# A change to a kernel

A Trainium2 kernel in Tile. Each change is traced through the code before it is run; then its result is given, and at the end why.

## The inputs

From the reference program:

~~~python
D_MODEL = 1024
BATCH = 1
SEQ = 512
DEPTH = 2
HEAD_DIM = 64
CONV_CH = 256
CONV_WIDTH = 3
HGRN_HEADS = 4
HGRN_DK = 64
HGRN_DV = 64
HGRN_QK = HGRN_HEADS * HGRN_DK
HGRN_WIDTH = HGRN_HEADS * HGRN_DV
CHUNK = 64
FOX_HEADS = 8
FOX_WIDTH = FOX_HEADS * HEAD_DIM
Q_BLOCK = 128
MIX_WIDTH = CONV_CH + HGRN_WIDTH + FOX_WIDTH
MIX_IN_SIZES = (CONV_CH, CONV_CH, CONV_CH,
                HGRN_QK, HGRN_QK, HGRN_WIDTH, HGRN_WIDTH,
                FOX_WIDTH, FOX_WIDTH, FOX_WIDTH, FOX_HEADS)
MIX_IN = sum(MIX_IN_SIZES)
D_FF = 2816
EPS = 1e-6
MASK_VALUE = -1e30
kernel_name = "hybrid_parallel_conv_hgrn2_fox_macaron"
_drawn_inputs = setup_inputs
def setup_inputs(seed: int = 0) -> dict:
    key = jax.random.key(seed)
    ks = jax.random.split(key, 17)
    nrm = jax.random.normal
    f32 = jnp.float32
    return {
        "x": nrm(ks[0], (BATCH, SEQ, D_MODEL), f32),
        "ffn1_norm": 1.0 + 0.02 * nrm(ks[1], (DEPTH, D_MODEL), f32),
        "ffn1_w_in": nrm(ks[2], (DEPTH, D_MODEL, 2 * D_FF), f32) * D_MODEL ** -0.5,
        "ffn1_w_out": nrm(ks[3], (DEPTH, D_FF, D_MODEL), f32) * D_FF ** -0.5,
        "mix_norm": 1.0 + 0.02 * nrm(ks[4], (DEPTH, D_MODEL), f32),
        "w_mix_in": nrm(ks[5], (DEPTH, D_MODEL, MIX_IN), f32) * D_MODEL ** -0.5,
        "conv_w": nrm(ks[6], (DEPTH, CONV_WIDTH, CONV_CH), f32) * CONV_WIDTH ** -0.5,
        "hgrn_lb_logits": nrm(ks[7], (DEPTH, HGRN_QK), f32),
        "hgrn_out_gain": 1.0 + 0.02 * nrm(ks[8], (DEPTH, HGRN_DV), f32),
        "fox_q_gain": 1.0 + 0.02 * nrm(ks[9], (DEPTH, HEAD_DIM), f32),
        "fox_k_gain": 1.0 + 0.02 * nrm(ks[10], (DEPTH, HEAD_DIM), f32),
        "fox_f_bias": 2.0 + 0.5 * nrm(ks[11], (DEPTH, FOX_HEADS), f32),
        "w_mix_out": nrm(ks[12], (DEPTH, MIX_WIDTH, D_MODEL), f32) * MIX_WIDTH ** -0.5,
        "ffn2_norm": 1.0 + 0.02 * nrm(ks[13], (DEPTH, D_MODEL), f32),
        "ffn2_w_in": nrm(ks[14], (DEPTH, D_MODEL, 2 * D_FF), f32) * D_MODEL ** -0.5,
        "ffn2_w_out": nrm(ks[15], (DEPTH, D_FF, D_MODEL), f32) * D_FF ** -0.5,
    }
def setup_inputs(seed=0):
    import zlib
    import numpy as np
    out = dict(_drawn_inputs(seed))
    spreads = {}
    factors = {'ffn1_norm': 3.086,
     'hgrn_out_gain': 6.995,
     'fox_q_gain': 8.0,
     'fox_k_gain': 8.0,
     'ffn2_norm': 5.439}
    for name, (base, spread) in spreads.items():
        noise = np.random.default_rng([zlib.crc32(name.encode()), seed]).standard_normal(out[name].shape)
        drawn = base * np.exp(spread * noise) if base else spread * noise
        out[name] = __import__('jax').numpy.asarray(drawn.astype(out[name].dtype))
    for name, factor in factors.items():
        out[name] = (out[name] * factor).astype(out[name].dtype)
    return out
~~~

## The kernel

This version passes the check below. Parts that the changes do not touch are left out, as marked.

~~~python
from contextlib import ExitStack
import concourse.bass as bass
import concourse.tile as tile
from concourse import mybir
from concourse._compat import with_exitstack
from concourse.masks import make_identity
F32 = mybir.dt.float32
F32R = mybir.dt.float32r
BF16 = mybir.dt.bfloat16
U8 = mybir.dt.uint8
I32 = mybir.dt.int32
AF = mybir.ActivationFunctionType
ALU = mybir.AluOpType
AX = mybir.AxisListType
LNEXP = "natural_log_exp_and_others"
SILU = "silu_and_others"
NOSYNC = mybir.DependencyInfo(mybir.DependencyClass.NoSync, mybir.DependencyReason.DATA)
BANKS = {"mm": 3, "sc": 2, "pt": 2, "po": 1}
LOOK, LAG = 3, 1
P = 128
T = 512
D = 1024
DEPTH = 2
KD = D // P
FF = 2816
NFF = FF // P
CHUNKS = ((0, 8), (8, 8), (16, 6))
SKEW_HELD, SKEW_MOVING = 16, 48
EPS = 1e-6
CH = 64
NCH = T // CH
HD = 64
NH = 8
C_X, C_B, C_C, H_Q, H_F, H_I, H_G = (256 * i for i in range(7))
F_Q, F_K, F_V, F_F = 1792, 2304, 2816, 3328
class Trunk:
    def __init__(self, ctx, tc):
# ... lines 38 to 40 left out
        self.const = ctx.enter_context(tc.tile_pool(name="const", bufs=1))
        self.res = ctx.enter_context(tc.tile_pool(name="res", bufs=1))
        self.wp = ctx.enter_context(tc.tile_pool(name="wp", bufs=1))
        self.ps = ctx.enter_context(
            tc.tile_pool(name="ps", bufs=1, space=bass.MemoryType.PSUM)
        )
        self.ident = self.const.tile([P, P], F32, tag="ident", name="ident")
        make_identity(nc, self.ident)
        self.ones_mean = self.const.tile([P, P], F32, tag="ones_mean", name="ones_mean")
        nc.vector.memset(self.ones_mean, 1.0 / D)
        self.epsc = self.const.tile([P, 1], F32, tag="epsc", name="epsc")
        nc.vector.memset(self.epsc, EPS)
        self.xT = self.res.tile([P, KD, T], F32, tag="xT", name="xT")
# ... lines 54 to 58 left out
    def build_consts(self, scratch):
        nc = self.nc
        c = self.const
        self.ones_r = c.tile([1, P], F32, tag="ones_r", name="ones_r")
        nc.vector.memset(self.ones_r, 1.0)
        self.ones_blk = c.tile([P, P], F32, tag="ones_blk", name="ones_blk")
# ... lines 65 to 67 left out
        self.heads2 = c.tile([P, 2], F32, tag="heads2", name="heads2")
# ... lines 69 to 71 left out
        self.smask = c.tile([P, T], F32, tag="smask", name="smask")
        nc.vector.memset(self.smask, 1.0)
        nc.vector.memset(self.smask.rearrange("p (c t) -> p c t", t=CH)[:, :, 0:1], 0.0)
        self.identb = c.tile([P, P], BF16, tag="identb", name="identb")
        nc.vector.tensor_copy(self.identb, self.ident)
        self.utri = c.tile([P, T], F32R, tag="utri", name="utri")
        self.maskb = c.tile([P, P], BF16, tag="maskb", name="maskb")
        self.lmask = c.tile([P, 6, P], U8, tag="lmask", name="lmask")
# ... lines 80 to 90 left out
        nc.vector.tensor_copy(xf, x)
        later = scratch(F32)[:, :P]
        nc.vector.tensor_tensor(later, ftf, ptf, op=ALU.is_gt)
        a = scratch(F32)[:, :P]
        b = scratch(F32)[:, :P]
        for l in range(1, 7):
            nc.vector.tensor_scalar(a, xf, scalar1=float(2 ** (l - 1)), scalar2=None, op0=ALU.is_ge)
            nc.vector.tensor_scalar(b, xf, scalar1=float(2**l), scalar2=None, op0=ALU.is_lt)
            nc.vector.tensor_mul(a, a, b)
            nc.vector.tensor_mul(self.lmask[:, l - 1, :], a, later)
        nc.vector.tensor_scalar(self.maskb, later, scalar1=-1e30, scalar2=None, op0=ALU.mult)
        nc.vector.tensor_tensor(self.utri[:, :P], ftf, ptf, op=ALU.is_ge)
        of = scratch(F32)[:, P:]
        nc.vector.memset(of, 1.0)
        nc.vector.tensor_copy(self.utri[:, P:], of)
    def n(self, s):
        self.uid += 1
        return f"{s}_{self.uid}"
    def bank(self, tag):
        return self.ps.tile([P, T], F32, tag=tag, name=self.n(tag), bufs=BANKS[tag])
    def next4(self):
        self.ntog += 1
        return [self.bank(t) for t in (("mm", "mm", "mm", "po"), ("sc", "sc", "pt", "pt"))[self.ntog % 2]]
    def table(self, name):
        p = self.nc.scalar.preload_act_table_set(name)
        for user in self.tab_users:
            self.tc.add_manual_dep(p.ins, user, NOSYNC, reason="table order")
        self.tab_users = []
        self.tab = p.ins.name
    def act(self, out, in_, func, **kw):
        i = self.nc.scalar.activation(out, in_, func, **kw)
        if self.tab is not None:
            self.tc.add_manual_dep(i.ins, self.tab, NOSYNC, reason="table order")
        self.tab_users.append(i.ins.name)
    def follow(self, engine, i):
        if engine in self.chain:
            self.tc.add_manual_dep(i.ins, self.chain[engine], NOSYNC, reason="opening order")
        self.chain[engine] = i.ins.name
    def granule(self, parts, kk, ahead=True, skew=0):
        nc = self.nc
        c = sum(ap.shape[1] for ap in parts)
        st = self.wp.tile([P, 1024], F32, tag="st", name=self.n("st"), bufs=2)
        s3 = st[:, : kk * c].rearrange("p (k c) -> p k c", k=kk)
        at = 0
# ... lines 135 to 142 left out
    def parted(self, src, pieces=1, skew=0):
        nc = self.nc
        n = src.shape[1]
        hl = self.wp.tile([P, 2 * 1024 + 64], F32R, tag="hl", name=self.n("hl"), bufs=3)
        hh, ll = (hl[:, a + skew : a + skew + n] for a in (0, 1024))
        w = n // pieces
        for c in range(0, n, w):
            hi, lo = hh[:, c : c + w], ll[:, c : c + w]
            a = nc.scalar.copy(hi, src[:, c : c + w])
            b = nc.vector.tensor_sub(lo, src[:, c : c + w], hi)
            if pieces > 1:
                self.follow("a", a)
                self.follow("v", b)
        return hh, ll
    def mm3(self, acc, ah, al, bh, bl, first, last):
        nc = self.nc
        nc.tensor.matmul(acc, ah, bh, start=first, stop=False, skip_group_check=True)
        nc.tensor.matmul(acc, ah, bl, start=False, stop=False, skip_group_check=True)
        nc.tensor.matmul(acc, al, bh, start=False, stop=last, skip_group_check=True)
    def stream(self, *args, **kw):
        for _ in self.stream_steps(*args, **kw):
            pass
    def stream_steps(self, jobs, parts_of, act, nk, mid=None, pre=None):
        k = 0
        while k < nk:
# ... lines 168 to 180 left out
            for n, ((acc, cols, toks, *more), j) in enumerate(order):
                if pre is not None and n == len(order) // 2:
                    pre(k, True)
                if isinstance(mid, tuple) and (k, len(order) // 2) == (mid[0], n):
                    mid[1]()
# ... lines 186 to 194 left out
    def xact(self, k):
        return self.xh[k], self.xl[k]
    def begin_norm(self, gain_ap):
        nc = self.nc
        self.gain = self.const.tile([P, KD], F32, tag="gain", name=self.n("gain"), bufs=2)
        nc.sync.dma_start(self.gain, gain_ap.rearrange("(k p) -> p k", p=P))
        self.sqacc = None
    def norm_part(self, j, pool, xj=None, part=None):
# ... lines 203 to 205 left out
        if part != 1:
            x2 = self.res.tile([P, 2, T], F32R, tag=f"x{j}", name=self.n("x2"))
# ... lines 208 to 217 left out
        if j == 0:
            self.sqacc = self.res.tile([P, T], F32, tag="sqa", name=self.n("sqa"))
            nc.scalar.activation(self.sqacc, xj, AF.Square)
        else:
            sq = pool.tile([P, T], F32, tag=self.tt, name=self.n("sq"), bufs=self.tb)
            nc.scalar.activation(sq, xj, AF.Square)
            nc.vector.tensor_add(self.sqacc, self.sqacc, sq)
    def rsqrt(self, out, v, r, t):
        nc = self.nc
        nc.scalar.activation(t, r, AF.Square)
        nc.vector.scalar_tensor_tensor(out=t, in0=v, scalar=EPS, in1=t, op0=ALU.add, op1=ALU.mult)
        nc.vector.tensor_scalar(t, t, scalar1=-0.5, scalar2=1.5, op0=ALU.mult, op1=ALU.add)
        nc.vector.tensor_mul(out, r, t)
    def end_norm(self, bank, pool):
        nc = self.nc
        nc.tensor.matmul(bank, self.ones_mean, self.sqacc, start=True, stop=True)
        r = pool.tile([P, T], F32, tag=self.tt, name=self.n("nr"), bufs=self.tb)
        t = pool.tile([P, T], F32, tag=self.tt, name=self.n("nt"), bufs=self.tb)
        self.table(LNEXP)
        self.act(r, bank, AF.Ln, bias=self.epsc)
        self.act(r, r, AF.Exp, scale=-0.5)
        self.inv = self.res.tile([P, T], F32, tag="inv", name=self.n("inv"))
        self.rsqrt(self.inv, bank, r, t)
    def ffn(self, w_in, w_out, next_gain, covered, begin=None, out=None):
        nc = self.nc
        tc = self.tc
        with tc.tile_pool(name=self.n("ffn"), bufs=1) as fp:
# ... lines 245 to 247 left out
            for f0, nf in CHUNKS:
                self.hh = [
                    fp.tile([P, 2, T], F32R, tag=f"hh{q}", name=self.n("hh")) for q in range(nf // 2)
                ]
                self.hl = [
                    fp.tile([P, 2, T], F32R, tag=f"hl{q}", name=self.n("hl")) for q in range(nf // 2)
# ... lines 254 to 265 left out
                for dg in range(2):
                    banks = self.next4()
                    def parts(k, kk, dg=dg):
                        r = slice((f0 + k) * P, (f0 + k + kk) * P)
                        return [w_out[r, dg * 512 : (dg + 1) * 512]]
                    spans = [slice(c, c + P) for c in (0, 128, 256, 384)]
                    self.stream(
                        [
                            (bk, slice(0, T), c) if last else (bk, c, None)
                            for bk, c in zip(banks, spans)
                        ],
                        parts, lambda k: (self.hh[k // 2][:, k % 2, :], self.hl[k // 2][:, k % 2, :]), nf,
                    )
                    if last:
# ... lines 280 to 296 left out
    def cover(self, fp, w_in, covered, begin, then):
# ... lines 298 to 300 left out
        for f in range(0, covered, 2):
            banks = self.next4()
            def parts(k, kk, f=f):
                r = slice(k * P, (k + kk) * P)
                return [w_in[r, f * P : (f + 2) * P], w_in[r, FF + f * P : FF + (f + 2) * P]]
            opening = f == 0
            def norm():
                self.end_norm(self.bank("pt" if self.ntog % 2 == 0 else "po"), fp)
                self.xparts = self.halves_of_x(fp)
                for _ in range(2 if begin is not None else 7):
                    next(self.xparts)
            self.stream(
                [(bk, slice(c, c + P), None) for bk, c in zip(banks, (0, 256, 128, 384))],
                parts, self.xact, KD,
                (2, norm) if opening and begin is None else None,
                (lambda *a: self.open_x(x, gain, fp, *a)) if opening and begin else None,
            )
            if opening and begin is not None:
                nt = iter(["xh4", "xl4", "xh5", "xl5", "xh6", "xl6", "hh2", "hl2", "hh3", "hl3"])
                self.build_consts(lambda dt: fp.tile([P, T], dt, tag=next(nt), name=self.n("c")))
# ... lines 321 to 329 left out
            def finish(f=f, banks=banks):
                for i in range(2):
                    self.finish(fp, f, i, banks[2 * i], banks[2 * i + 1])
# ... lines 333 to 335 left out
    def finish(self, fp, f, i, pg, pu):
        nc = self.nc
        gi = fp.tile([P, T], F32, tag="g1", name=self.n("gi"), bufs=2)
        ui = fp.tile([P, T], F32, tag="u2", name=self.n("ui"), bufs=2)
        nc.vector.tensor_mul(gi, pg, self.inv)
        nc.vector.tensor_mul(ui, pu, self.inv)
        self.act(gi, gi, AF.Silu)
        nc.vector.tensor_mul(ui, gi, ui)
        hh, hl = self.hh[f // 2][:, i, :], self.hl[f // 2][:, i, :]
        nc.scalar.copy(hh, ui)
        nc.vector.tensor_sub(hl, ui, hh)
    def halves_of_x(self, fp):
        nc = self.nc
        H = T // 2
        xn = []
        for q in range(4):
            xq = fp.tile([P, 2, T], F32, tag=("hh2", "hl2", "hh3", "hl3")[q], name=self.n("xn"))
# ... lines 353 to 358 left out
            xn.append(xq)
        quarter = lambda a, b: [xn[2 * a + i][:, :, b * H : (b + 1) * H] for i in range(2)]
        both = lambda t: [t[:, 2 * i : 2 * i + 2, :] for i in range(2)]
        def minus(out, a, b):
            for o, u, v in zip(out, a, b):
                nc.vector.tensor_sub(o, u, v)
            return out
        self.xc = {}
        def part(name, src):
            c = len(self.xc)
            hi, lo = (
                fp.tile([P, 4, H], F32R, tag=f"x{w}{c}", name=self.n("xc")) for w in "hl"
            )
            for h, l, u in zip(both(hi), both(lo), src):
                nc.scalar.copy(h, u)
                nc.vector.tensor_sub(l, u, h)
            self.xc[name] = hi, lo
# ... lines 376 to 378 left out
        t1 = both(fp.tile([P, 4, H], F32, tag="S", name=self.n("T"), bufs=3))
# ... lines 380 to 386 left out
    def halved(self, fp, w_in, fa, fb, f0):
        nc = self.nc
        H = T // 2
        ORDER = ("P1", "P2", "P6", "P5", "P7", "P3", "P4")
        steps = [(f, p) for f in range(fa, fb, 2) for p in ORDER]
        raw, sums, parts = {}, {}, {}
        def load(f):
            for q in range(4):
                t = self.res.tile(
# ... lines 396 to 405 left out
        def combine(f, name):
            a11, a12, a21, a22 = (raw[f, q] for q in range(4))
            s = lambda i: sums[f, i]
            t = s(2) if name == 4 else fp.tile([P, 4, 2 * P], F32, tag="S", name=self.n("S"), bufs=3)
            a, b, op = {
                1: lambda: (a21, a22, ALU.add),
                2: lambda: (s(1), a11, ALU.subtract),
                3: lambda: (a11, a21, ALU.subtract),
                4: lambda: (a12, s(2), ALU.subtract),
            }[name]()
            nc.vector.tensor_tensor(t, a, b, op=op)
            sums[f, name] = t
        def prepare(f, p):
            a11, a12, a21, a22 = (raw[f, q] for q in range(4))
            if p in ("P7", "P3"):
                combine(f, 3 if p == "P7" else 4)
            src = {
                "P1": a11, "P2": a12, "P6": sums.get((f, 2)), "P5": sums.get((f, 1)),
                "P7": sums.get((f, 3)), "P3": sums.get((f, 4)), "P4": a22,
            }[p]
            hi, lo = self.parted(src.rearrange("p k c -> p (k c)"), skew=SKEW_HELD)
            parts[f, p] = [a.rearrange("p (k c) -> p k c", k=4) for a in (hi, lo)]
        def product(f, p, bank, first, last):
            hi, lo = parts.pop((f, p))
            xh, xl = self.xc[p]
            for i in range(2):
                acc, c = bank[:, i * H : (i + 1) * H], slice(i * P, (i + 1) * P)
                for k in range(4):
                    self.mm3(
                        acc, hi[:, k, c], lo[:, k, c], xh[:, k, :], xl[:, k, :],
                        first and i == 0 and k == 0, last and i == 1 and k == 3,
                    )
        tmp = lambda tag: fp.tile([P, T], F32, tag=tag, name=self.n(tag), bufs=2)
        LEAD = 2
# ... lines 440 to 443 left out
        for n, (f, p) in enumerate(steps):
# ... lines 445 to 454 left out
            if p == "P1":
                self.ntog += 1
                a, b, c = (
                    self.bank(t) for t in (("mm", "mm", "mm"), ("sc", "sc", "pt"))[self.ntog % 2]
                )
            product(
# ... lines 461 to 480 left out
            else:
                q = (f - f0) // 2
                pair = lambda t: t.rearrange("p (i t) -> p i t", i=2)
                y = fp.tile([P, 2, T], F32, tag="S", name=self.n("y"), bufs=3)
                nc.vector.tensor_mul(y[:, :, H:], pair(g2), pair(u2))
                nc.vector.tensor_mul(y[:, :, :H], pair(g1), pair(a))
                nc.scalar.copy(self.hh[q], y)
                nc.vector.tensor_sub(self.hl[q], y, self.hh[q])
            yield
    def lower_bounds(self, logits):
        nc = self.nc
        with self.tc.tile_pool(name="lbt", bufs=1) as tp:
            lg = tp.tile([P, DEPTH, 2], F32, tag="lg", name="lg")
            nc.sync.dma_start(lg, logits.rearrange("l (r p) -> p l r", p=P))
            m = tp.tile([P, 2], F32, tag="m", name="m")
# ... lines 496 to 498 left out
            e = tp.tile([P, DEPTH, 2], F32, tag="e", name="e")
# ... lines 500 to 502 left out
            s = tp.tile([P, 2], F32, tag="s", name="s")
# ... lines 504 to 509 left out
            self.lb = self.const.tile([P, DEPTH, 2], F32, tag="lb", name="lb")
            self.lb1 = self.const.tile([P, DEPTH, 2], F32, tag="lb1", name="lb1")
            cum = tp.tile([P, 2], F32, tag="cum", name="cum")
            nc.vector.tensor_copy(cum, e[:, 0, :])
            for l in range(DEPTH):
                if l:
                    nc.vector.tensor_add(cum, cum, e[:, l, :])
                d = tp.tile([P, 2], F32, tag="d", name="d", bufs=2)
# ... lines 518 to 525 left out
            one = tp.tile([P, DEPTH, 2], F32, tag="one", name="one")
# ... lines 527 to 534 left out
    def mix(self, l, w, w_out, conv_w, out_gain, q_gain, k_gain, f_bias, next_gain):
        nc, tc = self.nc, self.tc
        FM2 = [slice(0, P), slice(P, 2 * P)]
        TOK = [slice(c, c + P) for c in (0, 128, 256, 384)]
        with tc.tile_pool(name=self.n("mix"), bufs=1) as mp:
            col = lambda name, n: mp.tile([P, n], F32, tag=name, name=self.n(name))
            pair = lambda p, tag, dt=F32: [
                p.tile([P, T], dt, tag=f"{tag}{i}", name=self.n(tag)) for i in range(2)
# ... lines 543 to 546 left out
            og, qkg, fb, cw = col("og", 1), col("qkg", 1), col("fb", NH), col("cw", 6)
            as_col = lambda v: v.rearrange("(p o) -> p o", o=1)
            for h in range(2):
                nc.gpsimd.dma_start(og[64 * h : 64 * h + 64, :], as_col(out_gain))
# ... lines 551 to 558 left out
            def cols(*spans):
                return lambda k, kk: [w[k * P : (k + kk) * P, a : a + n] for a, n in spans]
            def features_steps(spans, banks, mid=None):
                bs = [self.bank(t) for t in banks]
                yield from self.stream_steps(
                    [(b, c, None) for b, c in zip(bs, FM2)], cols(*spans), self.xact, KD, mid
                )
                return bs
            def features(*args):
                g = features_steps(*args)
                while True:
                    try:
                        next(g)
                    except StopIteration as e:
                        return e.value
            def tokens(a, banks=("mm", "mm")):
                bs = [self.bank(t) for t in banks]
                jobs = []
                for i in range(4):
                    acc = bs[i // 2][:, 256 * (i % 2) : 256 * (i % 2) + 256]
                    jobs.append((acc, slice(0, 256), TOK[i]) + ((False,) if i % 2 else ()))
                yield from self.stream_steps(jobs, cols((a, 256)), self.xact, KD)
                return bs
            with tc.tile_pool(name=self.n("hg"), bufs=1) as hp:
                self.tt, self.tb = "t", 8
                bz = features([(H_F, 256)], ("mm", "mm"), lambda: self.end_norm(self.bank("pt"), hp))
                bg = features([(H_G, 256)], ("mm", "po"))
                inv = self.inv
# ... lines 587 to 596 left out
                for i in range(4):
                    nc.tensor.matmul(
                        ib[:, i : i + 1], inv[0:1, TOK[i]], self.ones_r[0:1, 0:1],
                        start=True, stop=True,
                    )
                self.invc, self.inv2 = col("invc", 4), col("inv2", 4)
# ... lines 603 to 608 left out
                for i in range(2):
                    nc.vector.tensor_mul(q[i], bq[i], inv)
                bv = [self.bank(t) for t in ("mm", "sc", "sc", "mm")]
                self.stream(
                    [(bv[i][:, :264], slice(0, 264), TOK[i]) for i in range(4)],
                    cols((H_I, 256), (F_F, 8)), self.xact, KD,
                )
                v = hp.tile([P, 4, 256], F32, tag="v", name=self.n("v"))
                zf = mp.tile([P, 4, NH], F32, tag="zf", name=self.n("zf"))
# ... lines 618 to 621 left out
                    nc.vector.scalar_tensor_tensor(
                        out=zf[:, i, :], in0=bv[i][:, 256:264], scalar=self.invc[:, i : i + 1],
                        in1=fb, op0=ALU.mult, op1=ALU.add,
                    )
                run = [self.hgrn(l, pr, hp, z[pr], q[pr], v, sg[pr], og) for pr in range(2)]
                half = [{}, {}]
                def projections():
                    for hf in range(2):
                        yield from self.fox_qkv(mp, hf, tokens, half)
                dense = projections()
                step = 0
                while run:
                    for g in list(run):
                        if next(g, "end") == "end":
                            run.remove(g)
                        step += 1
                        if step > 2:
                            next(dense, None)
                self.fox_decay(mp, zf)
                for _ in dense:
                    pass
            with tc.tile_pool(name=self.n("at"), bufs=1) as ap_:
                self.tt, self.tb = "t", 3
                self.yh += pair(ap_, "fyh0", F32R) + pair(ap_, "fyh1", F32R)
                self.yl += pair(ap_, "fyl0", F32R) + pair(ap_, "fyl1", F32R)
                inv2 = ap_.tile([P, T], F32, tag="t", name=self.n("iv2"), bufs=self.tb)
                nc.scalar.activation(inv2, inv, AF.Square)
                def conv():
                    for i in range(2):
                        bx, bc = yield from features_steps(
                            [(C_X + i * P, P), (C_C + i * P, P)], ("mm", "mm")
                        )
                        self.conv_in(ap_, i, bx, bc, inv2, cw)
                    bb = yield from features_steps([(C_B, 256)], ("mm", "mm"))
                    for i in range(2):
                        self.conv_out(ap_, i, bb[i])
                def beside(attend, dense):
                    for n, _ in enumerate(attend):
                        if n >= 2:
                            next(dense, None)
                    for _ in dense:
                        pass
                self.begin_norm(next_gain)
                order = [2, 3, 4, 5, 0, 1, 6, 7]
                def rows(k0, a, n):
                    return lambda k, kk: [
                        w_out[order[k0 + k] * P : (order[k0 + k] + kk) * P, a : a + n]
                    ]
                def act(k0):
                    return lambda k: (self.yh[order[k0 + k]], self.yl[order[k0 + k]])
                def add(j, bank):
                    nc.vector.tensor_add(self.xT[:, j, :], bank, self.xT[:, j, :])
                def most():
                    for dg in range(4):
                        banks = [self.bank("mm") for _ in range(2)]
                        yield from self.stream_steps(
                            [(bk, c, None) for bk, c in zip(banks, FM2)],
                            rows(0, 256 * dg, 256), act(0), 6,
                        )
                        for i in range(2):
                            add(2 * dg + i, banks[i])
                beside(self.fox_attend(ap_, 0, half[0], qkg), conv())
                beside(self.fox_attend(ap_, 1, half[1], qkg), most())
                self.ntog = 0
                for dg in range(2):
                    banks = self.next4()
                    self.stream(
                        [(bk, c, None) for bk, c in zip(banks, TOK)],
                        rows(6, 512 * dg, 512), act(6), 2,
                    )
                    for i in range(4):
                        j = 4 * dg + i
                        add(j, banks[i])
                        self.norm_part(j, ap_)
    def conv_in(self, pool, i, px, pc, inv2, cw):
        nc = self.nc
        u = pool.tile([P, T], F32, tag="t", name=self.n("cu"), bufs=self.tb)
        y = self.mp.tile([P, T], F32, tag=f"cyl{i}", name=self.n("cy"))
        nc.scalar.copy(y, px)
        nc.vector.tensor_mul(u, pc, inv2)
        nc.vector.tensor_mul(u, u, y)
        tap = lambda j: cw[:, 2 * j + i : 2 * j + i + 1]
        nc.scalar.activation(y, u, AF.Copy, scale=tap(2))
        nc.vector.scalar_tensor_tensor(
            out=y[:, 1:], in0=u[:, : T - 1], scalar=tap(1), in1=y[:, 1:], op0=ALU.mult, op1=ALU.add
        )
        nc.vector.scalar_tensor_tensor(
            out=y[:, 2:], in0=u[:, : T - 2], scalar=tap(0), in1=y[:, 2:], op0=ALU.mult, op1=ALU.add
        )
        self.cy = getattr(self, "cy", {})
        self.cy[i] = y
    def conv_out(self, pool, i, pb):
        nc = self.nc
        y = self.cy[i]
        u = pool.tile([P, T], F32, tag="t", name=self.n("cu"), bufs=self.tb)
        nc.vector.tensor_mul(u, pb, self.inv)
        nc.vector.tensor_mul(u, y, u)
        self.yl[i] = self.mp.tile([P, T], F32R, tag=f"cyl{i}", name=self.n("cyl"))
        nc.scalar.copy(self.yh[i], u)
        nc.vector.tensor_sub(self.yl[i], u, self.yh[i])
    def hgrn(self, l, pr, hp, z, q, v, sg, og):
        nc = self.nc
        tmp = lambda: hp.tile([P, T], F32, tag="t", name=self.n("t"), bufs=self.tb)
        own = lambda tag, shape: hp.tile(shape, F32, tag=f"{tag}{pr}", name=self.n(tag))
        lb, lb1 = self.lb[:, l, pr : pr + 1], self.lb1[:, l, pr : pr + 1]
        h, t, n = tmp(), tmp(), tmp()
        nc.vector.tensor_scalar(h, z, scalar1=0.0, scalar2=0.5, op0=ALU.min, op1=ALU.mult)
        nc.vector.tensor_sub(t, h, z)
        self.act(h, h, AF.Exp)
        self.act(n, t, AF.Exp)
        lf, k, b = own("lf", [P, T]), own("k", [P, T]), own("b", [P, T])
        nc.vector.scalar_tensor_tensor(out=lf, in0=n, scalar=lb, in1=h, op0=ALU.mult, op1=ALU.add)
        nc.vector.tensor_add(n, n, h)
        self.act(lf, lf, AF.Ln)
        self.act(n, n, AF.Ln)
        nc.vector.tensor_sub(lf, lf, n)
        nc.vector.tensor_tensor_scan(b, self.smask, lf, 0.0, op0=ALU.mult, op1=ALU.add)
        nc.vector.tensor_sub(t, t, n)
        self.act(k, t, AF.Exp, bias=lb1)
        kb = own("kb", [P, T])
        nc.vector.scalar_tensor_tensor(
            out=kb, in0=t, scalar=lb1, in1=b, op0=ALU.add, op1=ALU.subtract
        )
        yield
        b3 = b.rearrange("p (c t) -> p c t", t=CH)
        kd = tmp()
        nc.vector.tensor_add(
            kd.rearrange("p (c t) -> p c t", t=CH),
            b3[:, :, CH - 1 : CH].to_broadcast([P, NCH, CH]),
            kb.rearrange("p (c t) -> p c t", t=CH),
        )
        self.act(kd, kd, AF.Exp)
        tb = self.bank("pt")
        for i in range(4):
            nc.tensor.transpose(tb[:, i * P : (i + 1) * P], kd[:, i * P : (i + 1) * P], self.ident)
        kt = tmp()
        nc.scalar.copy(kt, tb)
        dc = own("dc", [P, NCH])
        self.act(dc, b3[:, :, CH - 1], AF.Exp)
        nc.vector.memset(dc[:, 0:1], 0.0)
        qe = hp.tile([P, T], F32, tag=f"z{pr}", name=self.n("qe"))
        self.act(qe, b, AF.Exp)
        nc.vector.tensor_mul(qe, qe, q)
        yield
        U, dec, S = tmp(), tmp(), own("S", [P, HD, NCH])
        U3, dec3 = (a.rearrange("p (v c) -> p v c", c=NCH) for a in (U, dec))
        for par in range(2):
            ub = self.bank("pt")
            r = slice(CH * par, CH * par + CH)
            for hh in range(2):
                o = slice(64 * hh, 64 * hh + 64)
                for i in range(4):
                    nc.tensor.matmul(
                        ub[o, i * HD : (i + 1) * HD],
                        kt[r, i * P + 64 * hh : i * P + 64 * hh + 64],
                        v[r, i, pr * P + 64 * hh : pr * P + 64 * hh + 64], start=True, stop=True,
                    )
            nc.scalar.copy(
                U3[:, :, par::2], ub[:, :256].rearrange("p (i v) -> p v i", i=4)
            )
        nc.scalar.copy(dec3, dc.unsqueeze(1).to_broadcast([P, HD, NCH]))
        nc.vector.tensor_tensor_scan(
            S.rearrange("p v c -> p (v c)"), dec, U, 0.0, op0=ALU.mult, op1=ALU.add
        )
        yield
        A = own("A", [P, 2, 4, P])
        A8 = A.rearrange("p h i t -> p (h i) t")
        for lev in range(7):
            w = 2**lev // 2
            half = lambda a, i: a.rearrange("p (n two w) -> p n two w", two=2, w=w)[:, :, i, :]
            later = lambda a: half(a, 1).rearrange("p (i n) w -> p i n w", i=4)
            e = tmp()
            if lev < 2:
                if lev == 0:
                    nc.vector.tensor_mul(e, q, k)
                else:
                    self.act(half(e, 1), half(lf, 1), AF.Exp)
                    nc.vector.tensor_mul(half(e, 1), half(e, 1), half(q, 1))
                    nc.vector.tensor_mul(half(e, 0), half(e, 1), half(k, 0))
                sb = self.bank("sc")
                for i in range(4):
                    nc.tensor.matmul(
                        sb[:, i:8:4], e[:, i * P : (i + 1) * P], self.heads2, start=True, stop=True
                    )
                d = sb[:, :8].unsqueeze(2)
                if lev == 0:
                    nc.vector.tensor_mul(
                        A8, self.ident.unsqueeze(1).to_broadcast([P, 8, P]), d.to_broadcast([P, 8, P])
                    )
                else:
                    m = self.lmask[:, 0, 1::2].unsqueeze(1).to_broadcast([P, 8, P // 2])
                    nc.vector.copy_predicated(A8[:, :, 1::2], m, d.to_broadcast([P, 8, P // 2]))
                yield
                continue
            ref = b.rearrange("p (n s) -> p n s", s=2 * w)[:, :, w - 1 : w].to_broadcast(
                [P, T // (2 * w), w]
            )
            nc.vector.tensor_add(half(e, 0), half(kb, 0), ref)
            nc.vector.tensor_sub(half(e, 1), half(b, 1), ref)
            self.act(e, e, AF.Exp)
            nc.vector.tensor_mul(half(e, 1), half(e, 1), half(q, 1))
            for hh in range(2):
                sb = self.bank("sc")
                r = slice(64 * hh, 64 * hh + 64)
                for i in range(4):
                    c = slice(i * P, (i + 1) * P)
                    nc.tensor.matmul(sb[:, c], e[r, c], e[r, c], start=True, stop=True)
                nc.vector.copy_predicated(
                    later(A[:, hh].rearrange("p i t -> p (i t)")),
                    half(self.lmask[:, lev - 1, :], 1).unsqueeze(1).to_broadcast([P, 4, 64 // w, w]),
                    later(sb),
                )
            yield
        ob = self.bank("po")
        for hh in range(2):
            o = slice(64 * hh, 64 * hh + 64)
            for i in range(4):
                nc.tensor.matmul(
                    ob[o, i * P : (i + 1) * P],
                    v[:, i, pr * P + 64 * hh : pr * P + 64 * hh + 64],
                    A[:, hh, i, :], start=i == 0, stop=False, skip_group_check=True,
                )
        for hh in range(2):
            o = slice(64 * hh, 64 * hh + 64)
            for c in range(1, NCH):
                nc.tensor.matmul(
                    ob[o, c * CH : (c + 1) * CH], S[o, :, c - 1], qe[o, c * CH : (c + 1) * CH],
                    start=False, stop=c == NCH - 1, skip_group_check=True,
                )
        o, sq, r, t = tmp(), tmp(), tmp(), tmp()
        nc.scalar.activation(sq, ob, AF.Square)
        nc.scalar.copy(o, ob)
        yield
        mb = self.bank("sc")
        nc.tensor.matmul(mb, self.ones_blk, sq, start=True, stop=True)
        self.act(r, mb, AF.Ln, bias=self.epsc)
        self.act(r, r, AF.Exp, scale=-0.5)
        self.rsqrt(r, mb, r, t)
        nc.vector.tensor_mul(o, o, r)
        nc.vector.scalar_tensor_tensor(out=o, in0=o, scalar=og, in1=sg, op0=ALU.mult, op1=ALU.mult)
        nc.scalar.copy(self.yh[2 + pr], o)
        nc.vector.tensor_sub(self.yl[2 + pr], o, self.yh[2 + pr])
    def fox_decay(self, mp, zf):
        nc = self.nc
        a = mp.tile([P, 4, NH], F32, tag="fa", name=self.n("fa"))
        lf = mp.tile([P, 4, NH], F32, tag="fl", name=self.n("fl"))
        nc.vector.scalar_tensor_tensor(out=a, in0=zf, scalar=-1.0, in1=zf, op0=ALU.mult, op1=ALU.min)
        self.act(a, a, AF.Exp)
        self.act(a, a, AF.Ln, bias=1.0)
        nc.vector.scalar_tensor_tensor(out=lf, in0=zf, scalar=0.0, in1=a, op0=ALU.min, op1=ALU.subtract)
        lh = mp.tile([P, 4, NH], F32R, tag="flh", name=self.n("flh"))
        ll = mp.tile([P, 4, NH], F32R, tag="fll", name=self.n("fll"))
        nc.scalar.copy(lh, lf)
        nc.vector.tensor_sub(ll, lf, lh)
        cb = self.bank("pt")
        for j in range(4):
            for part in (lh, ll):
                nc.tensor.matmul(
                    cb[:NH, j * P :], part[:, j, :], self.utri[:, : T - j * P],
                    start=j == 0 and part is lh, stop=j == 3 and part is ll,
                )
        self.negc = mp.tile([NH, 2, T], F32R, tag="negc", name=self.n("negc"))
        nc.scalar.activation(self.negc[:, 0, :], cb[:NH, :], AF.Copy, scale=-1.0)
        nc.vector.scalar_tensor_tensor(
            out=self.negc[:, 1, :], in0=cb[:NH, :], scalar=-1.0, in1=self.negc[:, 0, :],
            op0=ALU.mult, op1=ALU.subtract,
        )
    def fox_qkv(self, mp, hf, tokens, half):
        nc = self.nc
        qk = mp.tile([P, 4, 4, 2, HD], F32, tag="qk", name=self.n("qk"), bufs=2)
        for w, a in enumerate((F_Q, F_K)):
            for bi, bank in enumerate((yield from tokens(a + 256 * hf, ("mm", "po" if w and not hf else "mm")))):
                src = bank.rearrange("p (i h d) -> p i h d", i=2, h=4)
                s8 = lambda tag: mp.tile([P, 2, 4], F32, tag=tag, name=self.n(tag), bufs=2)
                out = qk[:, 2 * bi : 2 * bi + 2, :, w, :]
                m, r, t = s8("fm"), s8("fr"), s8("ft")
                nc.scalar.activation(out, src, AF.Square)
                nc.vector.reduce_sum(m, out, axis=AX.X)
                bc = lambda c: c[:, 2 * bi : 2 * bi + 2].unsqueeze(2).to_broadcast([P, 2, 4])
                nc.vector.tensor_mul(m, m, bc(self.inv2))
                self.act(r, m, AF.Ln, bias=self.epsc)
                self.act(r, r, AF.Exp, scale=-0.5)
                self.rsqrt(r, m, r, t)
                nc.vector.tensor_mul(r, r, bc(self.invc))
                nc.vector.tensor_mul(out, src, r.unsqueeze(3).to_broadcast([P, 2, 4, HD]))
        V = mp.tile([P, 4, 4, 2, HD], F32R, tag="V", name=self.n("V"), bufs=2)
        for bi, bank in enumerate((yield from tokens(F_V + 256 * hf))):
            for i in (2 * bi, 2 * bi + 1):
                src = bank[:, 256 * (i % 2) : 256 * (i % 2) + 256].rearrange("p (h d) -> p h d", d=HD)
                sc = self.invc[:, i : i + 1]
                nc.scalar.activation(V[:, i, :, 0, :], src, AF.Copy, scale=sc)
                nc.vector.scalar_tensor_tensor(
                    out=V[:, i, :, 1, :], in0=src, scalar=sc, in1=V[:, i, :, 0, :],
                    op0=ALU.mult, op1=ALU.subtract,
                )
        half[hf] = qk, V
    def fox_prep(self, pool, h, qk, g):
        nc = self.nc
        tl = lambda p, tag: pool.tile([p, T], F32R, tag=tag, name=self.n(tag), bufs=2)
        QA, QB, KA, KB = tl(P, "QA"), tl(66, "QB"), tl(P, "KA"), tl(66, "KB")
        nc.sync.dma_start(KB[64:66, :].bitcast(F32), self.negc[h : h + 1, :, :].bitcast(F32))
        nc.gpsimd.memset(QB[64:66, :].bitcast(F32), 1.0)
        b = self.bank("pt")
        for i in range(4):
            nc.tensor.transpose(
                b[:, i * P : (i + 1) * P], qk[:, i, h % 4].rearrange("p w d -> p (w d)"), self.ident
            )
        nc.scalar.activation(QA[:64, :], b[:64, :], AF.Copy, scale=g[:64, :])
        nc.scalar.activation(KA[64:, :], b[64:, :], AF.Copy, scale=g[64:, :])
        nc.sync.dma_start(QB[:64, :].bitcast(F32), QA[:64, :].bitcast(F32))
        nc.sync.dma_start(KA[:64, :].bitcast(F32), KA[64:, :].bitcast(F32))
        nc.vector.scalar_tensor_tensor(
            out=QA[64:, :], in0=b[:64, :], scalar=g[:64, :], in1=QA[:64, :],
            op0=ALU.mult, op1=ALU.subtract,
        )
        nc.vector.scalar_tensor_tensor(
            out=KB[:64, :], in0=b[64:, :], scalar=g[64:, :], in1=KA[64:, :],
            op0=ALU.mult, op1=ALU.subtract,
        )
        return QA, QB, KA, KB
    def fox_attend(self, pool, hf, qkv, g):
        nc = self.nc
        qk, V = qkv
        tl = lambda tag, n: pool.tile([P, T], F32, tag=tag, name=self.n(tag), bufs=n)
        def scores(ops, i):
            QA, QB, KA, KB = ops
            c, n = slice(i * P, (i + 1) * P), (i + 1) * P
            sb = self.bank("sc")
            nc.tensor.matmul(sb[:, :n], QA[:, c], KA[:, :n], start=True, stop=False)
            nc.tensor.matmul(sb[:, :n], QB[:, c], KB[:, :n], start=False, stop=False)
            nc.tensor.matmul(sb[:, c], self.identb, self.maskb, start=False, stop=True)
            s1 = lambda tag: pool.tile([P, 1], F32, tag=tag, name=self.n(tag), bufs=3)
            nm, rs = s1("nm"), s1("rs")
            nc.vector.tensor_reduce(nm, sb[:, :n], axis=AX.X, op=ALU.max, negate=True)
            pb = tl("P", 3)
            self.act(pb[:, :n], sb[:, :n], AF.Exp, bias=nm, accum_out=rs)
            nc.vector.reciprocal(rs, rs)
            if i == 3:
                nc.scalar.activation(pb[:, :n], pb[:, :n], AF.Copy, scale=rs)
            else:
                nc.vector.tensor_scalar(pb[:, :n], pb[:, :n], scalar1=rs, scalar2=None, op0=ALU.mult)
            return pb
        def values(h, i, PH, PL):
            if i == 1:
                self.ob = self.bank("po")
            t0 = (i - 1) * P
            for j in range(i + 1):
                u = 1 if j == i else 0
                for part in (PH, PL):
                    nc.tensor.matmul(
                        self.ob[:, t0 + u * P : t0 + 2 * P],
                        V[:, j, h % 4].rearrange("p a d -> p (a d)"),
                        part[:, j, u:, :].rearrange("p i t -> p (i t)"),
                        start=j == 0 and part is PH, stop=j == i and part is PL,
                    )
            if i < 3:
                return
            r = slice(64 * (h % 2), 64 * (h % 2) + 64)
            if h % 2 == 0:
                self.fo = tl("fo", 1)
            fo = self.fo
            ft = tl("t", self.tb)
            nc.scalar.copy(ft[r, :], self.ob[64:, :])
            nc.vector.tensor_add(fo[r, :], self.ob[:64, :], ft[r, :])
            if h % 2:
                kt = 4 + h // 2
                nc.scalar.copy(self.yh[kt], fo)
                nc.vector.tensor_sub(self.yl[kt], fo, self.yh[kt])
        late = []
        heads = range(4 * hf, 4 * hf + 4)
        items = [(h, i) for h in heads for i in range(4)]
        ops = {heads[0]: self.fox_prep(pool, heads[0], qk, g)}
        pb = {it: scores(ops[heads[0]], it[1]) for it in items[:LOOK]}
        for n, (h, i) in enumerate(items):
            yield
            if i == 0 and h + 1 in heads:
                ops[h + 1] = self.fox_prep(pool, h + 1, qk, g)
            if n + LOOK < len(items):
                h2, i2 = items[n + LOOK]
                pb[h2, i2] = scores(ops[h2], i2)
            if i % 2 == 0:
                PH, PL = (
                    pool.tile([P, 4, 2, P], F32R, tag=t_, name=self.n(t_), bufs=2)
# ... lines 1005 to 1008 left out
            for j in range(i + 1):
                nc.tensor.transpose(tb[:, j * P : (j + 1) * P], p[:, j * P : (j + 1) * P], self.ident)
            t3 = tb.rearrange("p (j t) -> p j t", j=4)[:, : i + 1, :]
            nc.scalar.copy(PH[:, : i + 1, i % 2, :], t3)
# ... lines 1013 to 1019 left out
    def turn_x(self):
        nc = self.nc
        res, self.xo = [], []
        for h in range(2):
            for i in range(4):
                b = self.bank(("mm", "sc")[self.ntog % 2])
                for q in range(4):
                    nc.tensor.transpose(
                        b[:, q * P : (q + 1) * P],
                        self.xT[:, h * 4 + q, i * P : (i + 1) * P], self.ident,
                    )
                o = self.res.tile([P, 2, T], F32, tag=f"x{4 * h + i}", name=self.n("xt"))
# ... lines 1032 to 1048 left out
    def open_rest(self, j, fp):
        self.nc.vector.tensor_copy(self.xT[:, j, :], self.xb[j])
        self.norm_part(j, fp, self.xb.pop(j), 1)
    def load_x(self, x, j, fp):
        nc = self.nc
        xs = fp.tile([P, T], F32, tag=f"x{'hl'[j % 2]}{j // 2}", name=self.n("xs"))
        xs = xs.rearrange("p (i d) -> p i d", i=4)
        nc.sync.dma_start(xs, x[0, :, j * P : (j + 1) * P].rearrange("(i p) d -> p i d", p=P))
        b = self.bank(("sc", "mm")[self.ntog % 2] if j % 4 < 3 else ("pt", "po")[self.ntog % 2])
        for i in range(4):
            nc.tensor.transpose(b[:, i * P : (i + 1) * P], xs[:, i, :], self.ident)
        return b
@with_exitstack
# ... lines 1062 to 1081 left out
_INS = [
# ... lines 1083 to 1086 left out
def kernel(**inputs):
# ... lines 1088 to 1092 left out
    for name in _INS:
        a = np.ascontiguousarray(inputs[name])
        arrays[f"in_{name}_dram"] = a
        args.append(
            nc.dram_tensor(
# ... lines 1098 to 1100 left out
    out = nc.dram_tensor("out_0_dram", (1, T, D), F32, kind="ExternalOutput").ap()
# ... lines 1102 to 1106 left out
~~~

## The check

Each version is built for the chip and then run in the instruction-level simulator with its race detector on. The run must end, and the outputs must be finite and agree with the reference within bounds. A version can fail by a data race, a semaphore race, a deadlock, NaN or inf, wrong values, a read of memory that it has not written, or a refusal by the build. The simulator fills memory that was never written with NaN and refuses most reads of bytes that still belong to an earlier tile. Tile gives a tile its slot at its first write; tiles of one tag take their slots in the order in which the code first writes them, while other ready work may be reordered; a deadlock over slots is found when the kernel is built. The race detector takes semaphore waits and drains, with what follows from them, as order. Queue order serves between TensorE's matmuls and transposes, except in the row-tile case below; on another engine it does not order a compute instruction's write after an earlier compute instruction's read, whatever the distance. It also counts as data races, when nothing orders them, two engines on one PSUM bank and 32-partition quadrant, reads included; two matmuls from different row tiles of one tiling mode into one bank and quadrant; and two Pool instructions in which different Q7 cores both read or both write the same 16 partitions, the cores being counted from each operand's start partition. A wait on an engine's compute instruction covers its earlier compute instructions. Most reads of SBUF or PSUM bytes last written under another tensor's name are refused, padding included.

## Change 1, to the kernel above

~~~diff
--- before.py
+++ after.py
@@ -789,7 +789,6 @@
         for lev in range(7):
             w = 2**lev // 2
             half = lambda a, i: a.rearrange("p (n two w) -> p n two w", two=2, w=w)[:, :, i, :]
-            later = lambda a: half(a, 1).rearrange("p (i n) w -> p i n w", i=4)
             e = tmp()
             if lev < 2:
                 if lev == 0:
@@ -820,17 +819,20 @@
             nc.vector.tensor_sub(half(e, 1), half(b, 1), ref)
             self.act(e, e, AF.Exp)
             nc.vector.tensor_mul(half(e, 1), half(e, 1), half(q, 1))
+            sb = self.bank("sc")
             for hh in range(2):
-                sb = self.bank("sc")
                 r = slice(64 * hh, 64 * hh + 64)
                 for i in range(4):
                     c = slice(i * P, (i + 1) * P)
-                    nc.tensor.matmul(sb[:, c], e[r, c], e[r, c], start=True, stop=True)
-                nc.vector.copy_predicated(
-                    later(A[:, hh].rearrange("p i t -> p (i t)")),
-                    half(self.lmask[:, lev - 1, :], 1).unsqueeze(1).to_broadcast([P, 4, 64 // w, w]),
-                    later(sb),
-                )
+                    nc.tensor.matmul(
+                        sb[:, 64 * (4 * hh + i) : 64 * (4 * hh + i) + 64],
+                        e[r, c], half(e[r, c], 1), start=True, stop=True,
+                    )
+            nc.vector.copy_predicated(
+                half(A8.rearrange("p a t -> p (a t)"), 1).rearrange("p (a n) w -> p a n w", a=8),
+                half(self.lmask[:, lev - 1, :], 1).unsqueeze(1).to_broadcast([P, 8, 64 // w, w]),
+                sb.rearrange("p (a n w) -> p a n w", a=8, w=w),
+            )
             yield
         ob = self.bank("po")
         for hh in range(2):
~~~

### Trace

1. The diff, hunk by hunk.
- Hunk 1 removes the helper `later` from the level loop of `hgrn`. It touches no buffer.
- Hunk 2a moves `sb = self.bank("sc")` out of the `hh` loop: one PSUM tile of tag "sc" per level instead of two (`BANKS["sc"]` is 2, tile `[128, 512]` fp32, one bank).
- Hunk 2b changes the matmul: output `sb[:, 64*(4*hh+i) : +64]`, stationary `e[r, c]`, moving `half(e[r, c], 1)`.
- Hunk 2c replaces two `copy_predicated` per level by one, over all of `A8`, with the mask broadcast to `[P, 8, 64 // w, w]` and all 512 columns of `sb` as source.

2. Is `later` still named anywhere in `hgrn`? Its two uses were in the removed `copy_predicated`. The `lev < 2` branch uses `half` only. The `later` in `build_consts` is a separate local tile, so no name is left dangling.

3. Shapes for the levels that reach the changed code, `lev` = 2..6, with `w = 2**lev // 2` = 2, 4, 8, 16, 32.
- `e[r, c]` is `[64, 128]`. `half(..., 1)` splits 128 as n × 2 × w and takes index 1, giving `[64, 64/w, w]`.
- lev 2: `[64, 32, 2]`, columns 2,3,6,7,...,126,127 of the block. lev 4: `[64, 8, 8]`, columns 8-15, 24-31, and so on. lev 6: `[64, 2, 32]`, columns 32-63 and 96-127.
- Each has 64 moving elements. K = 64, M = 128, N = 64, and the output slice is `[128, 64]`. The counts agree.
- The later dims of the moving operand step 2w and 1 elements inside one partition's row of `e`; partitions come from dim 0 only. It is an fp32 SBUF operand with the same start partition as the stationary one. Whether the builder wants equal ranks for a 3-D moving operand and a 2-D output, the Trainium skill does not say; no finding rests on it.

4. Output columns. hh = 0: i = 0..3 gives 0-63, 64-127, 128-191, 192-255. hh = 1: 256-319, 320-383, 384-447, 448-511. The eight slices are disjoint and cover 512 fp32 = 2048 bytes per partition, exactly one bank. All 128 partitions are written each time, so the one read of `sb` meets only bytes written under this tile's name.

5. Do the eight `start=True` matmuls damage each other? The Trainium skill, "PSUM — Partial Sum Buffer", states that a first matmul clears the written-bits of the bank on its quadrants and leaves data alone. Every matmul here has `start=True, stop=True` and overwrites its own 64 columns; nothing accumulates. Earlier slices keep their values.

6. Index agreement in `copy_predicated`.
- `A` is `[P, 2, 4, 128]`, and `A8` merges `(h i)`, so a = 4·hh + i. Flattened, it has 1024 columns. `half(..., 1)` gives `[P, 512/w, w]`, and the split with a = 8 gives `[P, 8, 64/w, w]`. Element (a, n, j) is column a·128 + n·2w + w + j.
- `sb` split with a = 8 and w: element (a, n, j) is column a·64 + n·w + j. The matmul for that a wrote there the product with moving column n·2w + w + j of block i.
- lev 2, a = 5 (hh 1, i 1), n = 3, j = 1: source column 320 + 7 = 327, moving column 15, destination `A[:, 1, 1, 15]`. lev 6, a = 7, n = 1, j = 31: source 511, moving column 127, destination `A[:, 1, 3, 127]`.
- The mask `half(self.lmask[:, lev-1, :], 1)` is `[P, 64/w, w]` on the same columns, broadcast over a.
The values selected equal those of the old `later(sb)`. `A` was fully written at lev 0 by `tensor_mul(A8, ...)`, so unselected elements are defined. One input comes from PSUM, and all operands start at partition 0.

7. Which part of the array does each matmul use? `r = slice(64 * hh, 64 * hh + 64)`. For hh = 0 both operands start at partition 0, for hh = 1 at partition 64, each with 64 partitions. The Trainium skill, "TensorE: Matmul & The Clock Gate", states that the row position follows the operands' start partition, and that matmuls in distinct row groups run concurrently, starting a few nanoseconds apart. So the hh = 0 matmuls are row tile 0 (rows 0-63) and the hh = 1 matmuls are row tile 64 (rows 64-127), both 64 rows by 128 columns, one tiling mode. Both write `sb[:, ...]`, partitions 0-127, all four quadrants.

8. What kept the two row tiles apart before, and what does now? In the old code `sb = self.bank("sc")` stood inside the `hh` loop, so hh = 0 and hh = 1 wrote two different tiles. Either they held different banks, or a reused slot waited for the release of the earlier tile after its `copy_predicated`. That VectorE read between the two groups is removed, with the wait it implied. Now the TensorE sequence at lev 2 is (hh 0; i 0,1,2,3) then (hh 1; i 0,1,2,3), all into one tile.
- Is there a data dependency from (0, 3) to (1, 0)? They write columns 192-255 and 256-319, and both only read `e`, which is complete after `tensor_mul(half(e, 1), half(e, 1), half(q, 1))`. That wait sits before the first matmul and orders nothing between the groups.
- Tile gives two TensorE instructions on one bank queue order only. The check states that queue order does not serve across row tiles, and that two matmuls from different row tiles of one tiling mode into one bank and quadrant count as a data race.
- Do disjoint columns help? The PSUM page cited in step 5 warns that the unit of collision is bank and quadrant, whatever the address, and that different row tiles must be synchronised by software.
- Could work from the interleaved `fox_qkv` or the other `hgrn` generator fall between the groups? No `yield` lies between them in program order, and no printed line makes (1, 0) wait on a semaphore that follows (0, 3).
So (hh 0, i 3) and (hh 1, i 0) write one bank, quadrants 0-3, from different row tiles without order. This recurs at levels 2 to 6, for both `pr` and both layers.

9. For contrast, the unchanged matmuls in `hgrn`. The `ub` loop takes a new bank per `par`, which is its row tile. The final `S[o, :, c-1]` matmuls vary the row tile with hh but write `ob[o, ...]`, different quadrants. The changed loop has neither separation.

10. Slots. Tag "sc" is asked for once per level instead of twice. Each `sb` is released after its one `copy_predicated`, which needs only its eight matmuls and the earlier writes of `A`. No new cycle forms, and no SBUF or PSUM space grows. Parts of `stream_steps` are left out and are not relied on.

11. Weighing. Names, shapes, coverage of `sb`, written-bits and index mapping all close (steps 2-6), and slots close (step 10). The one fault is in step 8, present on every schedule, and first met at lev 2 of `hgrn` for `pr` = 0 in layer 0, at the first hh = 1 matmul. The version is expected to build and then be stopped by the race detector for a PSUM bank conflict between row tiles.

Verdict before the run: it fails with a data race (chance of passing: 5 in 100).

### Result

The version failed with a data race.

~~~text
PsumBankConflict: PSUM bank conflict (core 0): PE WRITE(sc_532_4176) and the earlier PE WRITE(sc_532_4176) both use PSUM bank 0, partitions 0-31, and nothing orders them: the earlier instruction is PE instruction #2690 and engine PE is only synchronized with PE instructions through #2662. PSUM collision: two Tensor Engine matmuls from different row tiles (stationary operands at SBUF partitions 0 and 64, tiling mode 64x128) write the same PSUM bank quadrant (partitions 0-127 and 0-127) without ordering. The PE array runs different row tiles of one tiling mode concurrently; on trn2 this is NRT error 1004 (PSUM_COLLISION) at 4 or more fp32 columns per matmul and silently wrong sums at 1-2 columns.
Prior Instruction I-4180 :  PE Matmult out=[dt.float32@sc_532_4176_set+192:[[512, 128], [1, 64]]] in=[dt.float32@t_531_4171_set+386:[[512, 64], [4, 32], [1, 2]], dt.float32@t_531_4171_set+384:[[512, 64], [1, 128]]] start_tensor_calc=True stop_tensor_calc=True tile_size=(64, 128) tile_position=(0, 0) 
Current Instruction I-4181 :  PE Matmult out=[dt.float32@sc_532_4176_set+256:[[512, 128], [1, 64]]] in=[dt.float32@t_531_4171_set+32770:[[512, 64], [4, 32], [1, 2]], dt.float32@t_531_4171_set+32768:[[512, 64], [1, 128]]] start_tensor_calc=True stop_tensor_calc=True tile_size=(64, 128) tile_position=(64, 0) 
~~~

## Trying a fix

Step 8 found this: I-4180, row tile 0, writes sc_532_4176+192 and I-4181, row tile 64, writes +256 of PSUM bank 0, unordered. A repair must separate the hh groups; one bank per hh does so, keeping 64-column products but splitting the merged read.

~~~diff
--- before.py
+++ after.py
@@ -820,18 +820,18 @@
             self.act(e, e, AF.Exp)
             nc.vector.tensor_mul(half(e, 1), half(e, 1), half(q, 1))
-            sb = self.bank("sc")
             for hh in range(2):
+                sb = self.bank("sc")
                 r = slice(64 * hh, 64 * hh + 64)
                 for i in range(4):
                     c = slice(i * P, (i + 1) * P)
                     nc.tensor.matmul(
-                        sb[:, 64 * (4 * hh + i) : 64 * (4 * hh + i) + 64],
+                        sb[:, 64 * i : 64 * i + 64],
                         e[r, c], half(e[r, c], 1), start=True, stop=True,
                     )
-            nc.vector.copy_predicated(
-                half(A8.rearrange("p a t -> p (a t)"), 1).rearrange("p (a n) w -> p a n w", a=8),
-                half(self.lmask[:, lev - 1, :], 1).unsqueeze(1).to_broadcast([P, 8, 64 // w, w]),
-                sb.rearrange("p (a n w) -> p a n w", a=8, w=w),
-            )
+                nc.vector.copy_predicated(
+                    half(A[:, hh].rearrange("p i t -> p (i t)"), 1).rearrange("p (i n) w -> p i n w", i=4),
+                    half(self.lmask[:, lev - 1, :], 1).unsqueeze(1).to_broadcast([P, 4, 64 // w, w]),
+                    sb[:, :256].rearrange("p (i n w) -> p i n w", i=4, w=w),
+                )
             yield
         ob = self.bank("po")
~~~

Two live tiles of tag "sc" hold different banks, and a reused slot waits for the earlier copy_predicated, so the row tiles never share a bank without order. Four 64-column products fill columns 0-255, exactly what is read. The slot requests return to two per level, as in the passing kernel. The remaining risk is the new views or a fault hidden behind the first; both look small, since the failing version built with similar views. Chance of passing: 93 in 100.

The patched version passed the check.

The pass confirms that separate tiles per `hh` remove the conflict and that 64-column products agree within bounds; the patched version was not run on a chip. The patch cures the fault. It gives up the one bank per level and the merged `copy_predicated` over `A8`, whose own values no run checked. The other printed row splits in `hgrn` use separate banks or quadrants and need no mending.

## Why change 1 failed

The deciding rule agrees with the Trainium skill, "PSUM — Partial Sum Buffer": row tiles of one tiling mode run concurrently, so software must keep them from writing one bank and quadrant at the same time. The kernel before the change had the same row split, protected by a new tile per `hh`.

By that page a chip is harmed too: error 1004 from 4 fp32 columns per matmul, and these write 64 (not run on a chip).

The trace in hindsight. Step 8 decided it, on step 7's row tiles.

One false phrase, step 10: "needs only its eight matmuls and the earlier writes of `A`". The `copy_predicated` also reads `self.lmask`, written in `build_consts`; no slot cycle follows. Step 11's "present on every schedule" is more than the trace proves: Tile may place other ready work between the groups, and the run shows only its own schedule.

Settled: step 3's doubt, since the 3-D moving operand built and appears in I-4180. Step 11's level 2 is confirmed; "`pr` = 0 in layer 0" is likely, but not named in the message. The values of the merged `a=8` copy remain unchecked; the patched version copies per head.

To carry over. When several matmuls are packed into one PSUM tile to save banks or evacuation copies, compare the start partitions of their operands. Different row tiles of one tiling mode writing the same quadrants need separate banks, or a wait or an explicit drain between them, even on disjoint columns.
